# A change to a kernel

A Trainium2 kernel in Tile. Each change is traced through the code before it is run; then its result is given, and at the end why.

## The inputs

From the reference program:

~~~python
D_MODEL = 1024
BATCH = 1
SEQ = 2048
DEPTH = 1
HEAD_DIM = 64
ATT_WIDTH = D_MODEL // 2
N_ATT_HEADS = ATT_WIDTH // HEAD_DIM
DIL_PATTERNS = ((128, 1), (512, 4), (2048, 16))
POOL_WIDTH = D_MODEL - ATT_WIDTH
POOL_WINDOWS = (2, 4, 8, 16)
N_POOL_GROUPS = len(POOL_WINDOWS)
POOL_GROUP_DIM = POOL_WIDTH // N_POOL_GROUPS
IN_WIDTH = 3 * ATT_WIDTH + POOL_WIDTH
MIX_WIDTH = ATT_WIDTH + POOL_WIDTH
D_FF = ((8 * D_MODEL // 3 + 127) // 128) * 128
CONV_WIDTH = 3
PLE_DIM = 256
EPS = 1e-6
kernel_name = "hybrid_dilated_attn_multiscale_pool_block"
_drawn_inputs = setup_inputs
def setup_inputs(seed: int = 0) -> dict:
    key = jax.random.key(seed)
    ks = jax.random.split(key, 20)
    f32 = jnp.float32
    def nrm(k, shape, scale):
        return jax.random.normal(k, shape, f32) * scale
    return {
        "x": nrm(ks[0], (BATCH, SEQ, D_MODEL), 1.0),
        "p": nrm(ks[1], (DEPTH, BATCH, SEQ, PLE_DIM), 1.0),
        "ln_mix": 1.0 + nrm(ks[2], (DEPTH, D_MODEL), 0.02),
        "w_in": nrm(ks[3], (DEPTH, D_MODEL, IN_WIDTH), D_MODEL ** -0.5),
        "pool_w": nrm(ks[4], (DEPTH, N_POOL_GROUPS, POOL_GROUP_DIM, POOL_GROUP_DIM), POOL_GROUP_DIM ** -0.5),
        "pool_scale": 1.0 + nrm(ks[5], (DEPTH, POOL_WIDTH), 0.1),
        "w_out": nrm(ks[6], (DEPTH, MIX_WIDTH, D_MODEL), MIX_WIDTH ** -0.5),
        "ln_ffn": 1.0 + nrm(ks[7], (DEPTH, D_MODEL), 0.02),
        "w_up": nrm(ks[8], (DEPTH, D_MODEL, 2 * D_FF), D_MODEL ** -0.5),
        "conv_w": nrm(ks[9], (DEPTH, CONV_WIDTH, 2 * D_FF), CONV_WIDTH ** -0.5),
        "conv_b": nrm(ks[10], (DEPTH, 2 * D_FF), 0.02),
        "w_down": nrm(ks[11], (DEPTH, D_FF, D_MODEL), D_FF ** -0.5),
        "ln_ple": 1.0 + nrm(ks[12], (DEPTH, D_MODEL), 0.02),
        "w_ple_gate": nrm(ks[13], (DEPTH, D_MODEL, D_MODEL), D_MODEL ** -0.5),
        "w_ple": nrm(ks[14], (DEPTH, PLE_DIM, D_MODEL), PLE_DIM ** -0.5),
        "ln_final": 1.0 + nrm(ks[15], (D_MODEL,), 0.02),
    }
def setup_inputs(seed=0):
    import zlib
    import numpy as np
    out = dict(_drawn_inputs(seed))
    spreads = {}
    factors = {'ln_mix': 4.524, 'ln_ffn': 4.694, 'conv_b': 4.798, 'ln_ple': 8.0, 'ln_final': 2.861}
    for name, (base, spread) in spreads.items():
        noise = np.random.default_rng([zlib.crc32(name.encode()), seed]).standard_normal(out[name].shape)
        drawn = base * np.exp(spread * noise) if base else spread * noise
        out[name] = __import__('jax').numpy.asarray(drawn.astype(out[name].dtype))
    for name, factor in factors.items():
        out[name] = (out[name] * factor).astype(out[name].dtype)
    return out
~~~

## The kernel

This version passes the check below. Parts that the changes do not touch are left out, as marked.

~~~python
import itertools
import math
from contextlib import ExitStack
import concourse.bass as bass
import concourse.tile as tile
from concourse import mybir
from concourse.masks import make_identity
from concourse._compat import with_exitstack
F32 = mybir.dt.float32
F32R = mybir.dt.float32r
AF = mybir.ActivationFunctionType
ALU = mybir.AluOpType
PSUM = bass.MemoryType.PSUM
DRAM = bass.MemoryType.DRAM
P = 128
D = 1024
KD = D // P
S = 2048
H = 8
DH = 64
NPAIR = H // 2
FF = 2816
NF = FF // P
CH = 512
# ... lines 25 to 37 left out
CFG = {"tt": 2, "ee": 2, 'ord': [['B', 0], ['G', 0], ['M', 0], ['h', 2], ['N', 0], ['F', 0], ['nm', 0], ['p', 7], ['o', 8], ['ne', 0], ['V', 6], ['fm', 0], ['l', 2], ['W', 6], ['S', 1], ['fe', 0], ['T', 1]], 'perm': [3, 1, 2, 0], 'fp': [[0], [1], [2], [3]], 'np': [[0, -1], [1], [2], [3]], 'm': [9, 10, 13, 4, 6, 7]}
class Shared:
    pass
def fp(ap):
    return ap.bitcast(F32)
def rdma(nc, dst, src):
    nc.sync.dma_start(fp(dst) if dst.dtype == F32R else dst, fp(src) if src.dtype == F32R else src)
class Ticker:
    def __init__(self):
        self.todo = []
    def later(self, n, fn):
        self.todo.append([n, fn])
    def tick(self):
        due = []
        for e in self.todo:
            e[0] -= 1
            if e[0] <= 0:
                due.append(e)
        for e in due:
            self.todo.remove(e)
            e[1]()
    def flush(self):
        while self.todo:
            self.tick()
def split(nc, hi, lo, src, low=None):
    nc.scalar.copy(hi, src)
    (low or nc.gpsimd).tensor_tensor(lo, src, fp(hi), op=ALU.subtract)
def mm3(nc, ps, wh, wl, ah, al, first, last, again=False):
    nc.tensor.matmul(ps, wh, ah, start=first, stop=False, skip_group_check=again)
    nc.tensor.matmul(ps, wh, al, start=False, stop=False, skip_group_check=again)
    nc.tensor.matmul(ps, wl, ah, start=False, stop=last, skip_group_check=again)
# ... lines 69 to 109 left out
def add_square(nc, pool, acc, src, first, nsq=1, tile=None, eng=None):
# ... lines 111 to 113 left out
    else:
        sq = fp(tile("sq")) if tile else pool.tile([P, CH], F32, tag="sq", bufs=nsq, name="sq")
        if eng:
            eng.tensor_tensor(sq[:, :n], src, src, op=ALU.mult)
        else:
            nc.scalar.activation(sq[:, :n], src, AF.Square)
        nc.vector.tensor_tensor(acc[:, :n], acc[:, :n], sq[:, :n], op=ALU.add)
def normed(nc, g, hi, lo, src, inv, col, eng=None):
    gain = g.vec[:, col : col + 1]
    (eng or nc.vector).tensor_tensor(src, src, inv, op=ALU.mult)
    nc.scalar.activation(hi, src, AF.Copy, scale=gain)
    nc.vector.scalar_tensor_tensor(lo, src, gain, fp(hi), op0=ALU.mult, op1=ALU.subtract)
ACFG = dict(nk=3, sc=5, ml=[[1,3,5,11],[1,3,5,7]], pq=[], ph=[1,2,4,8], fi=1, mn=[1,2],ld=4, lu=2, la=3, a0=1, low=[[[1, 0], [1, 1], [1, 1], [0, 0]], [[0, 0]] * 4, [[0, 0]] * 4], man=("PE", "ACT", "DVE", "POOL"))
EN = dict(PE=mybir.EngineType.PE, ACT=mybir.EngineType.Activation, DVE=mybir.EngineType.DVE, POOL=mybir.EngineType.Pool)
def phase_project(tc, g, xT, w_in, pool_w, rcnt):
# ... lines 129 to 132 left out
    with ExitStack() as ctx:
        wres = ctx.enter_context(tc.tile_pool(name="a_w", bufs=1, reuse_waits="tile"))
        sb = ctx.enter_context(tc.tile_pool(name="a_sb", bufs=1, reuse_waits="tile"))
# ... lines 136 to 147 left out
        def fetch(c, grp, k):
            i = (grp * KD + k) % 3 if c == 0 and grp < 3 else 0
            tag, bufs = (("raw", 3), ("wuh", 3), ("wul", 3))[i]
            raw = sb.tile([P, 512], F32R if i else F32, tag=tag, bufs=bufs, name=f"wr{grp}_{k}")
            raw = fp(raw) if i else raw
            nc.sync.dma_start(raw, w_in[k * P : (k + 1) * P, grp * 512 : (grp + 1) * 512])
            return raw
        def load_w(pool, raw, grp, k, tag, bufs, low=None):
            hi = pool.tile([P, 512], F32R, tag=tag + "h", bufs=bufs, name=f"wh{grp}_{k}")
            lo = pool.tile([P, 512], F32R, tag=tag + "l", bufs=bufs, name=f"wl{grp}_{k}")
# ... lines 158 to 163 left out
        held = {}
        def loads(c):
# ... lines 166 to 169 left out
            for hf in range(2):
                xt = sb.tile([P, 4, CH], F32, tag="x", bufs=2, name=f"x{c}_{hf}")
                m = 2 if c == 0 else 4
                for a in range(0, 4, m):
                    ka = slice(4 * hf + a, 4 * hf + a + m)
# ... lines 175 to 187 left out
        def norm_a(st, k):
            xk = st.xs[k][:, : st.n]
            nc.vector.tensor_tensor(xk, xk, st.inv[:, : st.n], op=ALU.mult)
        def norm_b(st, k):
# ... lines 192 to 194 left out
            st.hn.append((hi[:, :n], lo[:, :n]))
            gain = g.vec[:, V_MIX + k : V_MIX + k + 1]
            nc.scalar.activation(hi[:, :n], st.xs[k][:, :n], AF.Copy, scale=gain)
            st.low = lambda: nc.vector.scalar_tensor_tensor(
                lo[:, :n], st.xs[k][:, :n], gain, fp(hi[:, :n]), op0=ALU.mult, op1=ALU.subtract
# ... lines 200 to 204 left out
        def fetch_to(i):
            while fetched[0] < len(wants) and wants[fetched[0]][0] <= i:
                _, c, grp, k = wants[fetched[0]]
# ... lines 208 to 210 left out
        def ahead(i):
            while done[0] < len(wants) and wants[done[0]][0] <= i:
# ... lines 213 to 217 left out
                raw = raws.pop((c, grp, k))
# ... lines 219 to 230 left out
        for c, (t0, n) in enumerate(chunks):
            cs = slice(t0, t0 + n)
            final = c == len(chunks) - 1
            nxt = None
            for gi, grp in enumerate((0, 1, 2, 3) if not final else (0, 1, 3, 2)):
                if gi == 2 and not final:
                    tk.later(2, lambda st=nxt: scale(st))
                    tk.later(5, lambda st=nxt: spread_(st))
                nt = 4 if grp != 2 else n // P
                ps = [psum.tile([P, CH], F32, tag="b1", name=f"z{c}_{grp}_{j}") for j in range(nt)]
                apart = final and grp == 2
                for k in range(KD if not apart else 0):
# ... lines 243 to 248 left out
                    ah, al = cur.hn[k]
                    for j in range(nt):
                        js = slice(j * P, (j + 1) * P)
                        if grp == 2:
                            mm3(nc, ps[j], ah[:, js], al[:, js], wh, wl, k == 0, k == KD - 1)
                        else:
                            mm3(nc, ps[j][:, :n], wh[:, js], wl[:, js], ah, al, k == 0, k == KD - 1)
                    tk.tick()
# ... lines 257 to 286 left out
                def by_inv():
                    if unscaled:
                        pu = ps[unscaled.pop(0)][:, :n]
                        nc.vector.tensor_tensor(pu, pu, inv, op=ALU.mult)
                by_inv()
                for j in range(nt):
                    if apart:
                        for k in range(KD):
                            js = slice(j * P, (j + 1) * P)
                            ah, al = cur.hn[k]
                            mm3(nc, ps[j], ah[:, js], al[:, js], *held[grp, k], k == 0, k == KD - 1)
                            if k % 4 == 3:
                                tk.tick()
# ... lines 300 to 302 left out
                    if grp == 0:
                        hi, lo = zpair("q", n)
                        nc.scalar.activation(hi, pj, AF.Copy, scale=QSCALE)
                        nc.vector.scalar_tensor_tensor(lo, pj, QSCALE, fp(hi), op0=ALU.mult, op1=ALU.subtract)
                        rdma(nc, g.qh[j][:, cs], hi)
                        rdma(nc, g.ql[j][:, cs], lo)
                    elif grp == 1:
                        hi, lo = (by_residue(z) for z in zpair("k", n))
                        nc.scalar.copy(hi, pr)
                        nc.vector.tensor_tensor(lo, pr, fp(hi), op=ALU.subtract)
                        rdma(nc, residues(g.kk[j][:, 0], t0, n), hi)
                        rdma(nc, residues(g.kk[j][:, 1], t0, n), lo)
                    elif grp == 2:
                        vt = sb.tile([P, H, 2, DH], F32R, tag="vt", bufs=NV, name="vt")
                        pv = ps[j].rearrange("p (h d) -> p h d", h=H)
                        if c == 0:
                            sc = cur.pw[:, j : j + 1]
                            nc.scalar.activation(vt[:, :, 0, :], pv, AF.Copy, scale=sc)
                            nc.vector.scalar_tensor_tensor(
                                vt[:, :, 1, :], pv, sc, fp(vt[:, :, 0, :]), op0=ALU.mult, op1=ALU.subtract
                            )
                        else:
                            nc.scalar.copy(vt[:, :, 0, :], pv)
                            nc.vector.tensor_tensor(vt[:, :, 1, :], pv, fp(vt[:, :, 0, :]), op=ALU.subtract)
                        for dst in (g.vn[t0 // P + j], g.vf[:, t0 // P + j]):
                            (nc.gpsimd if final else nc.sync).dma_start(
                                fp(dst.rearrange("r j h a d -> j r (h a d)")), fp(vt.rearrange("p h a d -> p (h a d)"))
# ... lines 330 to 339 left out
def pool_branch(nc, g, sb, psum, c, q, ps, t0, n, tail, rc, pw_h, pw_l, zpair, final):
    HALO = 15
    w = WINDOWS[q]
    cs = slice(t0, t0 + n)
# ... lines 344 to 351 left out
    def means():
        cur, first, have, i = u, 0, 1, 0
        while have < w:
# ... lines 355 to 357 left out
            eng.tensor_tensor(
                nxt[:, first : HALO + n], cur[:, first : HALO + n], cur[:, first - have : HALO + n - have], op=ALU.add
# ... lines 360 to 363 left out
        if c == 0:
            nc.vector.tensor_tensor(dl[:, :16], dl[:, :16], rc[:, q, :], op=ALU.mult)
            nc.vector.tensor_tensor(dl[:, :16], dl[:, :16], uu[:, :16], op=ALU.subtract)
            nc.vector.scalar_tensor_tensor(dl[:, 16:], dl[:, 16:], 1.0 / w, uu[:, 16:], op0=ALU.mult, op1=ALU.subtract)
        else:
            nc.vector.scalar_tensor_tensor(dl, dl, 1.0 / w, uu, op0=ALU.mult, op1=ALU.subtract)
        dh, dlo = zpair("d", n)
        nc.scalar.copy(dh, dl)
        def rest():
            nc.vector.tensor_tensor(dlo, dl, fp(dh), op=ALU.subtract)
            g.ticker.later(1 if final else ACFG["fi"], lambda: finish(dh, dlo))
        if final:
            rest()
        else:
            g.ticker.later(1, rest)
    def finish(dh, dlo):
        py = psum.tile([P, CH], F32, tag="py", name="py")[:, :n]
        mm3(nc, py, pw_h[:, q, :], pw_l[:, q, :], dh, dlo, True, True)
        sc = g.vec[:, V_PS + q : V_PS + q + 1]
        hi, lo = zpair("m", n)
        def emit():
            nc.scalar.activation(hi, py, AF.Copy, scale=sc)
            nc.vector.scalar_tensor_tensor(lo, py, sc, fp(hi), op0=ALU.mult, op1=ALU.subtract)
            nc.gpsimd.dma_start(fp(g.mh[4 + q][:, cs]), fp(hi))
            nc.gpsimd.dma_start(fp(g.ml[4 + q][:, cs]), fp(lo))
        g.ticker.later(1, emit)
    g.ticker.later(ACFG["ml"][1 if final else 0][q], means)
# ... lines 391 to 399 left out
def phase_attention(tc, g, mx, near_b, far_b):
# ... lines 401 to 403 left out
    with ExitStack() as ctx:
        sb = ctx.enter_context(tc.tile_pool(name="b_sb", bufs=1, reuse_waits="tile"))
        ps_n = ctx.enter_context(tc.tile_pool(name="b_n", bufs=1, space=PSUM, reuse_waits="tile"))
# ... lines 407 to 409 left out
        heads, steps, groups, pairs = {}, {}, {}, {}
        def load_qk(h):
            t = heads[h] = Shared()
            pr, e = h // 2, h % 2
            rows = slice(DH * e, DH * e + DH)
# ... lines 415 to 432 left out
        def load_v(pr, which, q):
            v = sb.tile([P, 4, 2, P], F32R, tag=which, bufs=4, name=f"{which}_{pr}_{q}")
# ... lines 435 to 438 left out
        def begin(s):
            h, n = divmod(s, NQ)
            if s % (2 * NQ) == 0:
                pt = pairs[h // 2] = Shared()
                pt.st1 = mx.tile([P, 2, 2, NQ], F32, tag="st1", bufs=2, name="st1")
                pt.st3 = mx.tile([P, 4, 2, 2, 4], F32, tag="st3", bufs=2, name="st3")
                pt.s1 = mx.tile([P, S], F32, tag="s1", bufs=2, name="s1")
                pt.s3 = mx.tile([P, 4, CH], F32, tag="s3", bufs=2, name="s3")
            st = steps[s] = Shared()
            st.n = n = n - n % 4 + CFG["perm"][n % 4]
            st.t, st.pt, st.e = heads[h], pairs[h // 2], h % 2
# ... lines 450 to 452 left out
            st.ns, st.fs = slice(256 - st.wn, 256), slice(256, 256 + st.wf)
            st.nm1, st.nm3 = st.pt.st1[:, 0, st.e, n : n + 1], st.pt.st3[:, st.r, 0, st.e, st.i : st.i + 1]
            st.d1, st.d3 = st.pt.st1[:, 1, st.e, n : n + 1], st.pt.st3[:, st.r, 1, st.e, st.i : st.i + 1]
            st.tt = sb.tile([P, 768], F32, tag="tt", bufs=CFG["tt"], name="tt")
            st.ee = sb.tile([P, 768], F32, tag="ee", bufs=CFG["ee"], name="ee")
        def far_scores(s):
# ... lines 459 to 462 left out
            cl = slice(st.i * P, (st.i + 1) * P)
            nc.tensor.matmul(st.fv, t.qr[:, st.r, cl], keys, start=True, stop=False)
            nc.tensor.matmul(st.fv, t.qlr[:, st.r, cl], keys, start=False, stop=True)
        def near_scores(s):
            st = steps[s]
            t, n = st.t, st.n
            if s == 0:
                near_bank.append(ps_n.tile([P, CH], F32, tag="n", name="sn"))
            st.nv = near_bank[0][:, (s % 2) * 256 : (s % 2) * 256 + st.wn]
            keys = tokens(t.ks, n) if st.nb == 1 else two_tiles(t.ks, n)
            qs = slice(n * P, (n + 1) * P)
            nc.tensor.matmul(st.nv, t.qhh[:, qs], keys, start=True, stop=False, skip_group_check=True)
            nc.tensor.matmul(st.nv, t.qll[:, qs], keys, start=False, stop=True, skip_group_check=True)
        def near_max(s):
            st = steps[s]
            nc.vector.tensor_tensor_reduce(
                st.tt[:, st.ns], st.nv, st.t.nb[:, 256 - st.wn :], 1.0, BIG, ALU.add, ALU.min, st.nm1
            )
        def far_max(s):
            st = steps[s]
            nc.vector.tensor_tensor_reduce(
                st.tt[:, st.fs], st.fv, st.t.fb[:, 512 - st.wf :], 1.0, BIG, ALU.add, ALU.min, st.nm3
# ... lines 485 to 491 left out
        def turn(s):
# ... lines 493 to 497 left out
            for b in range(2 - st.nb, 2 + st.nf):
                bs = slice(b * P, (b + 1) * P)
# ... lines 500 to 512 left out
        def low(s):
            st = steps.pop(s)
            nc.vector.tensor_tensor(st.dl, st.src, fp(st.dh), op=ALU.subtract)
        def near_pv(gi, kbs, first):
            gr, q0 = groups[gi], 4 * (gi % 4)
            for kb in kbs:
                if q0 + kb < 0:
                    continue
                m0, m1 = max(0, kb), min(3, kb + 1)
                b0, b1 = 4 * m0 + kb + 1, 4 * m1 + kb + 1
                kt = q0 + kb
                for pt in (gr.h, gr.l):
                    nc.tensor.matmul(
                        gr.o[1][:, m0 * P : (m1 + 1) * P],
                        vals[gi // 8, "v1", kt // 4][:, kt % 4, gi // 4 % 2, :],
                        pt[:, b0 : b1 + 1 : 4, :],
                        start=first,
                        stop=False,
                        skip_group_check=True,
                    )
                    first = False
        def far_pv(gi, kbs, first):
            gr = groups[gi]
            for kb in kbs:
                for pt in (gr.h, gr.l):
                    nc.tensor.matmul(
                        gr.o[0][:, kb * P :],
                        vals[gi // 8, "v3", gi % 4][:, kb, gi // 4 % 2, :],
                        pt[:, 6 * kb + 2 : 18 + kb : 5, :],
                        start=first,
                        stop=False,
# ... lines 544 to 550 stand in the diff
            mine = slice(DH * e, DH * e + DH)
            other = slice(DH * (1 - e), DH * (1 - e) + DH)
            return e, mine, other, pt.s1[:, q * CH : (q + 1) * CH] if near else pt.s3[:, q, :]
# ... lines 554 to 573 stand in the diff
            if part % 2 == 0:
                gr.__dict__.setdefault("o", []).append(ps_o.tile([P, CH], F32, tag="o", name="o"))
            if part < 2:
                far_pv(gi, CFG["fp"][2 * part], part == 0)
            else:
                near_pv(gi, CFG["np"][2 * part - 4], part == 2)
        def values_b(v):
            gi, part = v // 4, v % 4
            if part < 2:
                far_pv(gi, CFG["fp"][2 * part + 1], False)
            else:
                near_pv(gi, CFG["np"][2 * part - 3], False)
        def fold(v):
            gi, part = v // 4, v % 4
            if part == 1 and gi < LAST:
                copy_out(nc.scalar.copy, gi, False)
        def folded(v):
            gi, part = v // 4, v % 4
            if part % 2 and gi >= LAST:
                add_out(gi, part == 3)
            elif part == 3:
                copy_out(nc.vector.tensor_copy, gi, True)
            if part == 3:
                groups.pop(gi)
        def stats(s):
            if (s + 1) % (2 * NQ) == 0:
                pr = s // (2 * NQ)
                if pr < NPAIR - 1:
                    mix_stats(nc, g, mx, ps_t, pr, pairs[pr])
                else:
                    last_near(nc, g, mx, ps_t, pairs[pr])
        def mix(s):
            for pr in range(NPAIR - 1):
                d = s - (pr + 1) * 2 * NQ
                if d == 1:
                    mix_stats_store(nc, g, pr, pairs[pr])
                if d == 4:
                    mix_stats_load(nc, g, mx, pr, pairs[pr])
                if d == CFG["m"][0]:
                    mix_lift(nc, g, mx, pairs[pr])
# ... lines 614 to 625 stand in the diff
            nc.vector.tensor_copy(sel[:, c], g.ident[:8, c : 8 : NCH, None].to_broadcast([8, 2, DH]))
        with tc.manual_schedule(engines=set(EN.values())):
            for dst, src in load_qk(0):
                rdma(nc, dst, src)
            for q in range(4):
                for which in ("v3", "v1"):
                    rdma(nc, *load_v(0, which, q))
            queue = []
            stages = {
                "F": far_scores, "N": near_scores, "fm": far_max, "nm": near_max, "fe": far_exp, "ne": near_exp,
                "T": turn, "h": high, "l": low, "V": values, "W": values_b, "S": stats, "M": mix, "o": fold, "p": folded, "B": begin, "G": shifts
            }
            for s in range(NS + 10):
                if s < NS:
# ... lines 640 to 646 stand in the diff
                            rdma(nc, *load_v(pr, *V_STEPS[s - 2 * NQ * (pr - 1)]))
                if s == NS + 2:
                    last_far(nc, g, mx, ps_t, pairs[NPAIR - 1])
                    pieces = pairs[NPAIR - 1].pieces = last_weights(nc, mx, pairs[NPAIR - 1])
                for nm, lag in CFG["ord"]:
                    if 0 <= s - lag < NS or nm in "MG":
                        stages[nm](s - lag)
                for _ in range({NS + 3: 3, NS + 4: 2, NS + 5: 1}.get(s, 0)):
                    next(pieces)
    pairs[NPAIR - 1].sel = sel
    return pairs[NPAIR - 1]
def mix_stats(nc, g, sb, psum, pr, pt):
    tp = psum.tile([P, 1024], F32, tag="t", name="tps")
    nc.tensor.transpose(tp[:64, :P], pt.st1.rearrange("p a e n -> p (a e n)"), g.ident)
    far = tp[:16, CH:].rearrange("p (c r) -> p r c", r=4)
    for r in range(4):
        nc.tensor.transpose(far[:, r, :], pt.st3[:, r].rearrange("p a e i -> p (a e i)"), g.ident)
    sx = sb.tile([64, P], F32, tag="sx", name="sx")
    nc.vector.tensor_copy(sx, tp[:64, :P])
    sy = sb.tile([16, CH], F32, tag="sy", name="sy")
    nc.vector.tensor_copy(sy, tp[:16, CH:])
    pt.sx, pt.sy = sx, sy
def mix_stats_store(nc, g, pr, pt):
# ... lines 670 to 673 left out
    pt.sn = sb.tile([P, 2, 2, 16], F32, tag="sn", name="sn")
    pt.sf = sb.tile([P, 2, 2, 16], F32, tag="sf", name="sf")
# ... lines 676 to 683 left out
def last_near(nc, g, sb, psum, pt):
# ... lines 685 to 692 left out
    pt.near = [sb.tile([16, CH], F32, tag="sy", name="nr")[:8], sb.tile([P, CH], F32, tag="m3", bufs=1, name="nr")[:8]]
    for a in range(2):
        nc.vector.tensor_copy(pt.near[a], near[:8, a * CH : (a + 1) * CH])
def last_far(nc, g, sb, psum, pt):
# ... lines 697 to 701 left out
    pt.far = [sb.tile([8, CH], F32, tag="fr", bufs=2, name="fr") for _ in range(2)]
    for a in range(2):
        nc.scalar.copy(pt.far[a], far[:8, a * CH : (a + 1) * CH])
def last_weights(nc, sb, pt):
    both = (pt.near, pt.far)
    lo = sb.tile([P, CH], F32, tag="m1", bufs=1, name="lo")[:8]
    nc.vector.tensor_tensor(lo, pt.near[0], pt.far[0], op=ALU.min)
    yield
    for mx_, _ in both:
        nc.vector.tensor_tensor(mx_, lo, mx_, op=ALU.subtract)
    yield
    for ex, _ in both:
        nc.scalar.activation(ex, ex, AF.Exp)
    yield
    for ex, dn in both:
        nc.vector.tensor_tensor(dn, ex, dn, op=ALU.mult)
    yield
    nc.vector.tensor_tensor(lo, pt.near[1], pt.far[1], op=ALU.add)
    yield
    nc.vector.reciprocal(lo, lo)
    yield
    pt.w = []
    for ex, _ in both:
        hi, low = (sb.tile([P, CH], F32R, tag=f"wb{y}", bufs=2, name=f"w{y}")[:8] for y in range(2))
        nc.vector.tensor_tensor(ex, ex, lo, op=ALU.mult)
        nc.scalar.copy(hi, ex)
        nc.vector.tensor_tensor(low, ex, fp(hi), op=ALU.subtract)
        pt.w.append((hi, low))
    yield
def last_fetch(nc, ps, pt, c):
# ... lines 732 to 735 left out
    pt.__dict__.setdefault("wb", {})[c] = [ps[:, x * CH : (x + 1) * CH] for x in range(2)]
def mix_lift(nc, g, sb, pt):
    sn, st3 = pt.sn, pt.sf
    lo = sb.tile([P, 2, 16], F32, tag="lo", name="lo")
    nc.vector.tensor_tensor(lo, sn[:, 0], st3[:, 0], op=ALU.min)
    pt.wts = sb.tile([P, 2, 2, 16], F32, tag="wts", name="wts")
    ex = sb.tile([P, 2, 2, 16], F32, tag="ex", name="ex")
    nc.vector.tensor_tensor(ex[:, 0], lo, sn[:, 0], op=ALU.subtract)
    nc.vector.tensor_tensor(ex[:, 1], lo, st3[:, 0], op=ALU.subtract)
    nc.scalar.activation(pt.wts, ex, AF.Exp)
def mix_weights(nc, g, sb, pr, pt):
    sn, st3, wts = pt.sn, pt.sf, pt.wts
    dn = sb.tile([P, 2, 2, 16], F32, tag="dn", name="dn")
    nc.vector.tensor_tensor(dn[:, 0], wts[:, 0], sn[:, 1], op=ALU.mult)
    nc.vector.tensor_tensor(dn[:, 1], wts[:, 1], st3[:, 1], op=ALU.mult)
    nc.vector.tensor_tensor(dn[:, 0], dn[:, 0], dn[:, 1], op=ALU.add)
    rs = sb.tile([P, 2, 16], F32, tag="rs", name="rs")
    nc.vector.reciprocal(rs, dn[:, 0])
    nc.vector.tensor_tensor(wts, wts, rs[:, None, :, :].to_broadcast([P, 2, 2, 16]), op=ALU.mult)
    nc.gpsimd.dma_start(
        g.wd[pr].rearrange("ae (i r) -> i ae r", r=16), wts.rearrange("p a e r -> p (a e) r")
    )
def mix_fetch(nc, g, sb, q, pr, pt, c, bufs=2):
    cs = slice(c * CH, (c + 1) * CH)
    wb = []
    for a in range(2):
        w = sb.tile([P, CH], F32, tag=f"wb{a}", bufs=bufs, name=f"wb{a}")
        q.dma_start(w, g.wd[pr][2 * a : 2 * a + 2, None, cs].to_broadcast([2, DH, CH]))
        wb.append(w)
    pt.__dict__.setdefault("wb", {})[c] = wb
def mix_products(nc, g, sb, eng, pt, c):
    cs = slice(c * CH, (c + 1) * CH)
    wb = pt.wb.pop(c)
    m1 = sb.tile([P, CH], F32, tag="m1", bufs=1, name="m1")
    m3 = sb.tile([P, CH], F32, tag="m3", bufs=1, name="m3")
    eng.tensor_tensor(m1, pt.s1[:, cs], wb[0], op=ALU.mult)
    eng.tensor_tensor(
        m3.rearrange("p (i r) -> p i r", r=4),
        pt.s3.rearrange("p r i -> p i r")[:, c * P : c * P + P, :],
        wb[1].rearrange("p (i r) -> p i r", r=4),
        op=ALU.mult,
# ... lines 777 to 782 stand in the diff
def mix_store(nc, g, sb, eng, q, pr, pt, c):
    cs = slice(c * CH, (c + 1) * CH)
    hi = sb.tile([P, CH], F32R, tag="ah", bufs=3, name="ah")
    lo = sb.tile([P, CH], F32R, tag="al", bufs=3, name="al")
    mix_split(nc, eng, pt, hi, lo)
    def store():
        q.dma_start(fp(g.mh[pr][:, cs]), fp(hi))
        q.dma_start(fp(g.ml[pr][:, cs]), fp(lo))
    return store
def phase_rest(tc, g, mxs, mx, last_pair, xT, pT, w_out, w_up, w_down, w_gate, w_ple, outT):
    nc = tc.nc
    tk = g.ticker
    NW = 5
    with ExitStack() as ctx:
        sb = ctx.enter_context(tc.tile_pool(name="c_sb", bufs=1, reuse_waits="tile"))
        ps = Shared()
        def open_banks(i):
            st = ExitStack()
            ps.two = st.enter_context(tc.tile_pool(name=f"c_ps2{i}", bufs=2, space=PSUM, reuse_waits="tile"))
            ps.one = st.enter_context(tc.tile_pool(name=f"c_ps1{i}", bufs=4, space=PSUM, reuse_waits="tile"))
            return st
        def bank(name):
            return ps.one.tile([P, CH], F32, tag="b1", name=name)
# ... lines 806 to 830 left out
        cb = cctx.enter_context(tc.tile_pool(name="c_c", bufs=1, reuse_waits="tile"))
# ... lines 832 to 841 left out
        with tc.manual_schedule(engines={EN["DVE"], EN["ACT"]}):
            load_wo(ks[0])
            next(last_pair.pieces)
# ... lines 845 to 870 left out
        def sums_t(i, pool=None):
            if i < len(turns):
# ... lines 873 to 880 left out
                eng.tensor_tensor(t13[:, :CH], r0[:, CH:], r0[:, :CH], op=ALU.subtract)
                eng.tensor_tensor(t13[:, CH:], r1[:, :CH], r0[:, CH:], op=ALU.subtract)
                eng.tensor_tensor(r0[:, CH:], r1[:, :CH], t13[:, :CH], op=ALU.subtract)
        def sum_t4(i, pool=None):
            if i < len(turns):
# ... lines 886 to 888 left out
                ts[i].append(t4)
                if half:
                    nc.sync.dma_start(t4, g.td[f][:, 1024 + CH :])
                else:
                    nc.gpsimd.tensor_tensor(t4, r1[:, CH:], r0[:, CH:], op=ALU.subtract)
# ... lines 894 to 914 left out
        OPA, OPB = ("a11", "s2", "s1", "s4"), ("a12", "s3", "a22")
        A = {}
# ... lines 917 to 922 left out
        def split_operand(p, k, t):
            hi, lo = A[p][k]
            nc.scalar.copy(hi, t)
            (nc.gpsimd if k % 2 else nc.vector).tensor_tensor(lo, t, fp(hi), op=ALU.subtract)
        def prepare(half, pool, todo, nnt=6):
# ... lines 928 to 943 left out
            def step(k):
# ... lines 945 to 949 left out
                def norm(q):
# ... lines 951 to 953 left out
                    nc.vector.scalar_tensor_tensor(t[q], t[q], gain, inv[c], op0=ALU.mult, op1=ALU.mult)
                    if half and q == "a22":
                        emit(q, k, t[q])
                def sum_1():
# ... lines 958 to 960 left out
                    s1 = t["s1"] = t["a22"] if half else pool.tile([P, CH], F32, tag="nt", bufs=nnt, name="nt")
                    nc.vector.tensor_tensor(s1, t["a21"], t["a22"], op=ALU.add)
                    emit("s1", k, s1)
                def sum_3():
                    nc.vector.tensor_tensor(t["a21"], t["a11"], t["a21"], op=ALU.subtract)
                    emit("s3", k, t["a21"])
                def sum_2():
                    emit("a12", k, t["a12"])
                    nc.vector.tensor_tensor(t["a11"], t["s1"], t["a11"], op=ALU.subtract)
                    emit("s2", k, t["a11"])
                def sum_4():
                    nc.vector.tensor_tensor(t["a12"], t["a12"], t["a11"], op=ALU.subtract)
# ... lines 973 to 981 left out
        def hn_tiles(c, k):
            hi = hnp.tile([P, CH], F32R, tag="hnh", bufs=16, name=f"hnh{c}_{k}")
            lo = hnp.tile([P, CH], F32R, tag="hnl", bufs=16, name=f"hnl{c}_{k}")
            return hi, lo
        def mix_tiles(c, k):
            mh = cb.tile([P, CH], F32R, tag="m", bufs=16, name=f"mh{c}_{k}")
            ml = cb.tile([P, CH], F32R, tag="m", bufs=16, name=f"ml{c}_{k}")
            return mh, ml
        def load_mix(c, k):
            cs = slice(c * CH, (c + 1) * CH)
            mh, ml = mix_tiles(c, k)
            rdma(nc, mh, g.mh[k][:, cs])
            rdma(nc, ml, g.ml[k][:, cs])
            return mh, ml
        def out_norm(c, acc):
# ... lines 997 to 1000 left out
            tk.later(4, one)
        for c in range(NCH):
            cs = slice(c * CH, (c + 1) * CH)
# ... lines 1004 to 1008 left out
            def part(grp, kk):
                for k in kk:
                    for j in range(4):
                        js = slice((4 * grp + j) * P, (4 * grp + j + 1) * P)
                        mm3(nc, pss[grp][j], wo[k][0][:, js], wo[k][1][:, js], *mix[k], k == ks[0], k == ks[-1])
                    tk.tick()
                    if todo:
                        todo.pop(0)()
            def begin(grp):
                if grp == 0:
                    pss.append([bank(f"o{c}_{j}") for j in range(4)])
                else:
                    two = [bank2(f"o{c}_{4 + 2 * j}") for j in range(2)]
                    pss.append([two[j // 2][:, (j % 2) * CH : (j % 2 + 1) * CH] for j in range(4)])
                for j in range(4):
                    x = cb.tile([P, CH], F32, tag="xh1", bufs=10, name=f"xc{c}")
                    nc.sync.dma_start(x, xT[4 * grp + j, :, cs])
                    xs.append(x)
            squares = itertools.cycle((("sq", 1), ("dg", 2), ("dg", 2)))
            def square_tile(name):
                tag, bufs = next(squares)
                return cb.tile([P, CH], F32R, tag=tag, bufs=bufs, name=name)
            def end(grp):
                for j in range(4):
                    jj = 4 * grp + j
                    nc.vector.tensor_tensor(xs[jj], pss[grp][j], xs[jj], op=ALU.add)
                    nc.scalar.dma_start(g.h1[jj][:, cs], xs[jj])
                    add_square(nc, cb, acc, xs[jj], jj == 0, tile=square_tile)
                    hs.append(xs[jj])
            if c == 0:
                with tc.manual_schedule(engines={EN["DVE"], EN["ACT"]}):
                    def mixed(cc):
                        mix_products(nc, g, mx, nc.vector, last_pair, cc)
# ... lines 1042 to 1044 left out
                        else:
                            stores.append(mix_store(nc, g, mx, nc.vector, nc.sync, NPAIR - 1, last_pair, cc))
# ... lines 1047 to 1049 left out
                    for cc in range(2):
                        last_fetch(nc, bank2("wb"), last_pair, cc)
# ... lines 1052 to 1054 left out
                    last_fetch(nc, bank2("wb"), last_pair, 2)
# ... lines 1056 to 1058 left out
                    last_fetch(nc, bank2("wb"), last_pair, 3)
# ... lines 1060 to 1071 left out
                opa = octx.enter_context(tc.tile_pool(name="c_oa", bufs=1, side="right", reuse_waits="tile"))
# ... lines 1073 to 1097 left out
        while todo:
            todo.pop(0)()
# ... lines 1100 to 1108 left out
        def product(pst, p, i, w, first):
            wh, wl = W.pop((i, w))
            for k in range(HK):
                ksl = slice(k * P, (k + 1) * P)
                ah, al = A[p][k]
                for n, (x, y) in enumerate(((wh, ah), (wh, al), (wl, ah))):
# ... lines 1115 to 1117 left out
            tk.tick()
# ... lines 1119 to 1122 left out
        def conv_b(y, u, f, half):
            n = 1024
            nc.vector.scalar_tensor_tensor(y[:, 1:], u[:, : n - 1], coef(f, 1), y[:, 1:], op0=ALU.mult, op1=ALU.add)
            nc.vector.scalar_tensor_tensor(y[:, 2:], u[:, : n - 2], coef(f, 0), y[:, 2:], op0=ALU.mult, op1=ALU.add)
# ... lines 1127 to 1129 left out
            else:
                nc.vector.scalar_tensor_tensor(y[:, 0:1], hl[:, 1:2], coef(f, 1), y[:, 0:1], op0=ALU.mult, op1=ALU.add)
                nc.vector.scalar_tensor_tensor(y[:, 0:2], hl, coef(f, 0), y[:, 0:2], op0=ALU.mult, op1=ALU.add)
        def add(dst, pst):
            nc.vector.tensor_tensor(dst, dst, pst, op=ALU.add)
        FETCH = (("nt", 4), ("inv", 2))
        FETCH = [(t, n) for t, n in FETCH for _ in range(n)]
        class Refill:
# ... lines 1138 to 1140 left out
            def fetch(self):
                if self.n < len(self.todo):
# ... lines 1143 to 1145 left out
                    t = fp(t) if tag == "dg" else t
                    nc.sync.dma_start(t, g.op[self.half][p][k])
                    self.got.append(t)
                    self.n += 1
            def take(self, n=1):
                for _ in range(n):
# ... lines 1152 to 1160 left out
                    t = self.got.pop(0)
                    nc.scalar.copy(hi, t)
                    nc.vector.tensor_tensor(lo, t, fp(hi), op=ALU.subtract)
                    if m:
                        self.fetch()
        lo_, hi_ = slice(0, CH), slice(CH, 1024)
        units, dacts = {}, {}
        def first_units(n):
            raw = sb.tile([P, 1024], F32, tag="raw", bufs=2, name="rd")[:, :CH]
            nc.sync.dma_start(raw, w_down[n * P : (n + 1) * P, :CH])
            tag = ("a11", "s2", "s1")[n // 2]
            ra = opa.tile([P, CH], F32R, tag=tag, bufs=8, name="ra")
            nc.sync.dma_start(fp(ra), g.oq[0]["a11"][n])
            def rest():
                w = wtile()
                split(nc, w[:, :CH], w[:, CH:], raw, nc.vector)
                ah = opa.tile([P, CH], F32R, tag=tag, bufs=8, name="ah")
                al = opa.tile([P, CH], F32R, tag=tag, bufs=8, name="al")
                split(nc, ah, al, fp(ra), nc.vector)
                units[n] = (w[:, :CH], w[:, CH:]), (ah, al)
# ... lines 1181 to 1183 left out
        sums = []
        def results(pr):
# ... lines 1186 to 1192 left out
            x = fp(fb.tile([P, CH], F32R, tag="dg", bufs=2, name="x"))
            def sums_13():
                nc.vector.tensor_tensor(x, one[:, hi_], two[:, hi_], op=ALU.add)
                keep(half, "s1", q, x)
                nc.vector.tensor_tensor(one[:, hi_], one[:, lo_], one[:, hi_], op=ALU.subtract)
                keep(half, "s3", q, one[:, hi_])
            def sum_2():
                nc.vector.tensor_tensor(x, x, one[:, lo_], op=ALU.subtract)
                keep(half, "s2", q, x)
            def sum_4():
                nc.vector.tensor_tensor(two[:, lo_], two[:, lo_], x, op=ALU.subtract)
                keep(half, "s4", q, two[:, lo_])
            sums.extend([[0, sums_13], [2, sum_2], [4, sum_4]])
        first_f = [None]
        def due_sums():
            for e in sums[:]:
                e[0] -= 1
                if e[0] < 0:
                    sums.remove(e)
                    e[1]()
        def down_sums(q):
            b = []
            for r in (w_down[q * P : (q + 1) * P, :], w_down[(q + NP) * P : (q + NP + 1) * P, :]):
                for x in range(2):
                    t = fb.tile([P, CH], F32, tag="nt", bufs=4, name="nt")
                    nc.gpsimd.dma_start(t, r[:, x * CH : (x + 1) * CH])
                    b.append(t)
            def rest():
                b11, b12, b21, b22 = b
                for n, (o, x, y) in enumerate(((b11, b12, b11), (b12, b22, b12), (b22, b22, b11), (b21, b21, b22))):
                    nc.gpsimd.tensor_tensor(o, x, y, op=ALU.subtract)
                    nc.gpsimd.dma_start(g.dd[q][("t1", "t3", "t2", "t4")[n]], o)
            return rest
        with tc.manual_schedule(engines=set(EN.values())):
# ... lines 1227 to 1235 left out
            for i in range(len(turns) + 1):
# ... lines 1237 to 1259 left out
                def splits(slot):
                    if i == 0:
                        at = {4: (("b11", "t2"),), 5: (("t1", "t3"),), 6: (("b22", "b21"), ("t4",))}
                    else:
                        at = {2: (("b11", "t2"),), 4: (("t1", "t3"),), 6: (("b22", "b21"), ("t4",))}
# ... lines 1265 to 1353 left out
        psd = dctx.enter_context(tc.tile_pool(name="c_psd", bufs=1, space=PSUM, reuse_waits="tile"))
        fd = dctx.enter_context(tc.tile_pool(name="c_fd", bufs=1, reuse_waits="tile"))
# ... lines 1356 to 1372 left out
        def ahead(n):
            while nload[0] < min(n, len(order)):
# ... lines 1375 to 1382 left out
                ah = fd.tile([P, CH], F32R, tag="ah", bufs=7, name="ah")
                al = fd.tile([P, CH], F32R, tag="al", bufs=7, name="al")
# ... lines 1385 to 1397 left out
        for n, (half, x, q) in enumerate(order):
            pa, wb, chain, starts, (row, col) = SEQ[x]
            mine = "AB"[(half + (not chain)) % 2]
            def other(name, half=half):
                return psd.tile([P, CH], F32, tag="AB"[(half + 1) % 2], bufs=4, name=name)
            if q == 0:
# ... lines 1404 to 1408 left out
                if starts:
                    banks[mine] = [psd.tile([P, CH], F32, tag=mine, bufs=4, name="dn") for _ in range(4)]
# ... lines 1411 to 1456 left out
        db = ctx.enter_context(tc.tile_pool(name="c_d", bufs=1, reuse_waits="tile"))
# ... lines 1458 to 1482 left out
        for i, (t0, n, off, row) in enumerate(pieces):
            cs = slice(t0, t0 + n)
# ... lines 1485 to 1503 left out
            def close(j, gp, pl):
                o = j * n % CH
                if o == 0:
                    whole.append(db.tile([P, CH], F32, tag="h3", bufs=11, name="h3"))
# ... lines 1508 to 1566 left out
def tile_layer(ctx, tc, xT, pT, vec, w_in, pool_w, w_out, w_up, w_down, w_gate, w_ple, near_b, far_b, rcnt, outT, upto=9):
# ... lines 1568 to 1581 left out
    right = ctx.enter_context(tc.tile_pool(name="right", bufs=1, side="right"))
# ... lines 1583 to 1593 left out
    g.mh = per(KD, [P, S], F32R, "mh")
    g.ml = per(KD, [P, S], F32R, "ml")
# ... lines 1596 to 1605 left out
    with tc.manual_schedule(engines={mybir.EngineType.PE}):
        with tc.manual_schedule(engines={EN[e] for e in ACFG["man"]}):
            phase_project(tc, g, xT, w_in, pool_w, rcnt)
        if upto > 1:
            mxs = ExitStack()
            mx = mxs.enter_context(tc.tile_pool(name="b_mx", bufs=1, side="right", reuse_waits="tile"))
# ... lines 1612 to 1660 left out
def kernel(**inputs):
# ... lines 1662 to 1667 left out
    for name in _INS:
        a = laid[name]
        arrays[f"in_{name}_dram"] = a
        args.append(nc.dram_tensor(f"in_{name}_dram", a.shape, mybir.dt.from_np(a.dtype), kind="ExternalInput").ap())
# ... lines 1672 to 1676 left out
~~~

## The check

Each version is built for the chip and then run in the instruction-level simulator with its race detector on. The run must end, and the outputs must be finite and agree with the reference within bounds. A version can fail by a data race, a semaphore race, a deadlock, NaN or inf, wrong values, a read of memory that it has not written, or a refusal by the build. The simulator fills memory that was never written with NaN and refuses most reads of bytes that still belong to an earlier tile. Tile gives a tile its slot at its first write; tiles of one tag take their slots in the order in which the code first writes them, while other ready work may be reordered; a deadlock over slots is found when the kernel is built. The race detector takes semaphore waits and drains, with what follows from them, as order. Queue order serves between TensorE's matmuls and transposes, except in the row-tile case below; on another engine it does not order a compute instruction's write after an earlier compute instruction's read, whatever the distance. It also counts as data races, when nothing orders them, two engines on one PSUM bank and 32-partition quadrant, reads included; two matmuls from different row tiles of one tiling mode into one bank and quadrant; and two Pool instructions in which different Q7 cores both read or both write the same 16 partitions, the cores being counted from each operand's start partition. A wait on an engine's compute instruction covers its earlier compute instructions. Most reads of SBUF or PSUM bytes last written under another tensor's name are refused, padding included.

## Change 1, to the kernel above

~~~diff
--- before.py
+++ after.py
@@ -544,7 +544,7 @@
                         skip_group_check=True,
                     )
                     first = False
-        shift = []
+        sums = Ticker()
         def halves(pt, gi, near):
             h, q = divmod(gi, 4)
             e = h % 2
@@ -554,20 +554,18 @@
         def copy_out(copy, gi, near):
             e, mine, other, dst = halves(pairs[gi // 8], gi, near)
             o = groups[gi].o[near]
-            t = sb.tile([P, CH], F32, tag="ev", bufs=4, name="ev") if e else dst
+            t = sb.tile([P, CH], F32, tag="ev", bufs=5, name="ev")
             copy(t, o)
-            if e:
-                nc.sync.dma_start(dst[mine], t[mine])
-            shift.append(lambda: nc.gpsimd.dma_start(dst[mine], t[other], accum_op=ALU.add))
+            nc.sync.dma_start(dst[mine], t[other])
+            sums.later(3, lambda: nc.gpsimd.tensor_tensor(dst[mine], dst[mine], t[mine], op=ALU.add))
         def add_out(gi, near):
             e, mine, other, dst = halves(pairs[gi // 8], gi, near)
             o = groups[gi].o[near]
-            ev = sb.tile([P, CH], F32, tag="ev", bufs=4, name="ev")
+            ev = sb.tile([P, CH], F32, tag="ev", bufs=5, name="ev")
             nc.scalar.copy(ev[mine], o[other])
             nc.vector.tensor_tensor(dst[mine], o[mine], ev[mine], op=ALU.add)
         def shifts(s):
-            while shift:
-                shift.pop(0)()
+            sums.tick()
         def values(v):
             gi, part = v // 4, v % 4
             gr = groups[gi]
@@ -614,12 +612,14 @@
                 if d == CFG["m"][1]:
                     mix_weights(nc, g, mx, pr, pairs[pr])
                 for c in range(NCH):
-                    if d == CFG["m"][2] + CFG["m"][3] * c:
+                    at = d - 13 - (7 if pr < NPAIR - 2 else 5) * c
+                    if at == 0:
                         mix_fetch(nc, g, mx, nc.gpsimd, pr, pairs[pr], c)
-                    if d == CFG["m"][2] + CFG["m"][3] * c + CFG["m"][4]:
-                        mix_products(nc, g, mx, nc.gpsimd, pairs[pr], c)
-                    if d == CFG["m"][2] + CFG["m"][3] * c + CFG["m"][5]:
-                        mix_store(nc, g, mx, nc.gpsimd, nc.gpsimd, pr, pairs[pr], c)()
+                    if at == 6:
+                        ops[pr, c] = mix_steps(nc, g, mx, pr, pairs[pr], c)
+                    if (pr, c) in ops:
+                        next(ops[pr, c], None)
+        ops = {}
         near_bank = []
         sel = mx.tile([8, NCH, 2, DH], F32R, tag="sel", name="sel")
         for c in range(NCH):
@@ -640,7 +640,7 @@
                     h, n = divmod(s, NQ)
                     if n == 1 and h + 1 < H:
                         queue += load_qk(h + 1)
-                    if queue:
+                    if queue and n % 2:
                         rdma(nc, *queue.pop(0))
                     for pr in range(1, NPAIR):
                         if s - 2 * NQ * (pr - 1) in V_STEPS:
@@ -777,6 +777,30 @@
     )
     eng.tensor_tensor(m1, m1, m3, op=ALU.add)
     pt.m1 = m1
+def mix_steps(nc, g, sb, pr, pt, c):
+    cs = slice(c * CH, (c + 1) * CH)
+    wb = pt.wb.pop(c)
+    m1 = sb.tile([P, CH], F32, tag="m1", bufs=1, name="m1")
+    m3 = sb.tile([P, CH], F32, tag="m3", bufs=1, name="m3")
+    nc.gpsimd.tensor_tensor(m1, pt.s1[:, cs], wb[0], op=ALU.mult)
+    yield
+    nc.gpsimd.tensor_tensor(
+        m3.rearrange("p (i r) -> p i r", r=4),
+        pt.s3.rearrange("p r i -> p i r")[:, c * P : c * P + P, :],
+        wb[1].rearrange("p (i r) -> p i r", r=4),
+        op=ALU.mult,
+    )
+    yield
+    nc.gpsimd.tensor_tensor(m1, m1, m3, op=ALU.add)
+    yield
+    hi = sb.tile([P, CH], F32R, tag="ah", bufs=3, name="ah")
+    lo = sb.tile([P, CH], F32R, tag="al", bufs=3, name="al")
+    nc.gpsimd.tensor_copy(hi, m1)
+    nc.gpsimd.dma_start(fp(g.mh[pr][:, cs]), fp(hi))
+    yield
+    nc.gpsimd.tensor_tensor(lo, m1, fp(hi), op=ALU.subtract)
+    nc.gpsimd.dma_start(fp(g.ml[pr][:, cs]), fp(lo))
+    yield
 def mix_split(nc, eng, pt, hi, lo):
     eng.tensor_copy(hi, pt.m1)
     eng.tensor_tensor(lo, pt.m1, fp(hi), op=ALU.subtract)
~~~

### Trace

1. The diff, hunk by hunk.
 - Hunk 1: the list `shift` becomes a `Ticker` named `sums`.
 - Hunk 2: `copy_out` always copies into an "ev" tile (bufs 4 to 5). A sync DMA moves `t[other]` to `dst[mine]`, and a Pool add runs three ticks later. `shifts` becomes one tick per step.
 - Hunk 3: in `mix`, fetch, products and store change from offsets 13/19/20 with stride 4 to a stride of 7 or 5, with a generator in `ops` advanced once per step.
 - Hunk 4: the q/k loads are issued only on odd `n`.
 - Hunk 5: new `mix_steps` spreads products and store over five steps, on tags m1 and m3 (bufs 1) and ah, al (bufs 3).

2. Constants. `st1` is `[P, 2, 2, NQ]` and its transpose fills `tp[:64]`, so NQ = 16. `s // (2 * NQ)` gives the pair and NPAIR = 4, so the steps number 4 × 32 = 128 = NS. The loop runs s = 0..137.

3. `copy_out` values. For e = 1, mine is rows 64..127 and other is rows 0..63: `dst[64:128]` receives `t[0:64]` by DMA, then `t[64:128]` is added. For e = 0 the halves swap. The old sum was the same, and the other rows of dst belong to the other head. Does the Pool add have legal operands? `dst[mine]` and `t[mine]` start on the same partition and both lie in SBUF, which closes legality. The add reads what the DMA wrote under the same tile names, so Tile places the waits.

4. Does the tick come late for the consumer? A near copy of the last group of pair pr has v = 32pr+31 and lag 7, so s = 32pr+38, which is d = 6. "G" stands ahead of "p" in `ord`, so the ticks at d = 7, 8, 9 run it at d = 9. The products start at d = 19. For the last copies below LAST the latest possible group is 31: v = 127, s = 134, add at s = 137, still inside the loop. Closed by `range(NS + 10)`.

5. The "ev" slots: two copies per four steps, each held about three steps, against five slots. Room is ample. The pool total cannot be formed because its other tiles are left out; growth is 2 KiB per partition.

6. Reuse of s1 and s3 (bufs 2). Pair pr+2 first writes s3 at v = 32(pr+2)+1, lag 8, which is d = 41 of pair pr. With stride 7, chunk 3 has `at == 6` at d = 13 + 21 + 6 = 40: s1 is read at 40 and s3 at 41. "M" stands before "o" in `ord`, so the read precedes the new write in code order. For s1 the new write is at d = 42, after the read at 40. Tight, but it fits.

7. The wb tiles (bufs 2). For pr = 0: fetches at d = 13, 20, 27, 34; reads at 19/20, 26/27, 33/34, 40/41. For pr = 2: fetches at 13, 18, 23, 28; reads at 19/20, 24/25, 29/30, 34/35. At most two are alive at a time. The generator pops `pt.wb` at its first `next`, six steps after the fetch.

8. m1 and m3 within one pair. Each generator holds m1 for steps +0..+4 and the next begins at +5 or +7, so bufs 1 suffices between chunks. Across pairs: pr = 1 ends at s = 64 + 44 = 108 and pr = 2 starts at s = 96 + 19 = 115. Closed between chunks.

9. Who else uses these tags in the pool `mx`? `last_near` writes `sb.tile([P, CH], F32, tag="m3", bufs=1, name="nr")[:8]` as `near[1]`, and `last_weights` writes `lo` with `tag="m1", bufs=1`. All three are passed `mx`. When do they run? `stats` has lag 1, and for s − 1 = 127 it calls `last_near` at s = 128. `last_weights` is advanced three times at s = 131, twice at 132, once at 133.

10. Pair 2, stride 5, in steps.
 - Chunk 2: `at == 6` at d = 29, s = 125. m3 is written at 126 and last read at 127 by the add; m1 is last read at 129.
 - Chunk 3: `at == 6` at d = 13 + 15 + 6 = 34, s = 130. m1 is first written at 130, m3 at 131, the add comes at 132, `hi` at 133, `lo` with the last read of m1 at 134.
 
 Before the change, chunk 3's products ran at d = 13 + 12 + 6 = 31, s = 127, and its store at 128, ahead of `last_near` because "M" precedes "S". The new stride moves chunk 3 past that point.

11. Question: can the m3 slot pass from `near[1]` to chunk 3? The m3 first writes in code order are chunk 2 (126), `near[1]` (128), chunk 3 (131, in "M"). Chunk 3's m3 multiply on Pool must therefore wait until `near[1]` is released. Its last readers are pieces 4 and 5 at s = 132: `nc.vector.tensor_tensor(dn, ex, dn, op=ALU.mult)` and `nc.vector.tensor_tensor(lo, pt.near[1], pt.far[1], op=ALU.add)`.

12. What do those pieces need? Piece 1, at the end of s = 131, writes `lo` first, on tag m1. The m1 first writes in code order are chunk 3's m1 (130), then `lo` (131). So `lo` waits for the release of chunk 3's m1, whose last reader is `nc.gpsimd.tensor_tensor(lo, m1, fp(hi), op=ALU.subtract)` at s = 134. That follows `nc.gpsimd.tensor_tensor(m1, m1, m3, op=ALU.add)`, which reads chunk 3's m3.

13. The circle: chunk 3's m3 write waits for `near[1]`'s release; that needs piece 5, which writes `lo`; `lo` needs chunk 3's m1 released; that needs the add over chunk 3's m3. Could another order on the engines break it? No. Every link is either data or a slot of one buffer taken in the code's order of first writes. On DVE the block stands at piece 1, on Pool at the m3 multiply.

14. Remaining place: loads on odd `n` give eight slots per head, at n = 1..15. The length of `load_qk`'s list is in left-out lines, so whether it drains in time is not settled here. `ops` is bound before the first call of `mix`, and `next(..., None)` tolerates exhausted generators.

15. Ranking: the circle over the m1 and m3 slots at s = 130..134 is certain on every schedule and is found when slots are allotted at build, before any simulated value. The forecast is a deadlock.

Verdict before the run: it deadlocks (chance of passing: 3 in 100).

### Result

The version deadlocked.

~~~text
DeadlockException: Deadlock detected!
Tile m3_7688 (needed by I-7698, InstTensorTensor from kernel.py::787) is waiting for a slot of tag 'm3' (without tag= or offset=, a tile's tag is its name) of pool 'b_mx' (bufs=1); all of that tag's slots are held by nr_7658.
Tile lo_7703 (needed by I-7704, InstTensorTensor from kernel.py::708) is waiting for a slot of tag 'm1' of pool 'b_mx' (bufs=1); all of that tag's slots are held by m1_7687.
If the tiles on a line above must be live at the same time, raise bufs= for their tag or give some of them another tag.
  line 1697, in kernel: with tile.TileContext(nc) as tc:
~~~

## Trying a fix

Steps 10 to 13 found it: m3_7688 is chunk 3's m3, held off by nr_7658, `near[1]`; lo_7703 waits for m1_7687. Moving fetches to d = 12 and pair 2's stride to 4 puts chunk 3's add ahead of `last_near` without more space.

~~~diff
--- before.py
+++ after.py
@@ -613,5 +613,5 @@
                     mix_weights(nc, g, mx, pr, pairs[pr])
                 for c in range(NCH):
-                    at = d - 13 - (7 if pr < NPAIR - 2 else 5) * c
+                    at = d - 12 - (7 if pr < NPAIR - 2 else 4) * c
                     if at == 0:
                         mix_fetch(nc, g, mx, nc.gpsimd, pr, pairs[pr], c)
~~~

Pair 2's chunk 3 writes m1 at s = 126, m3 at 127 and adds at 128, where "M" precedes "S"; `lo` follows at 130, before piece 1 at 131. With stride 4 the old chunk's last m1 read still precedes the next write, and wb needs two slots. A hidden fault remains possible: the Pool adds on rows 64..127 use other Q7 cores than the full-tile products. Chance of passing: 66 in 100.

The patched version passed the check.

The pass bears out that the circle is gone: in code order chunk 3 now finishes with m3 before `last_near` takes it; the patched version was not run on a chip. The patch cures the fault. It gives up pair 2's stride of 5 and starts every pair's chunks one step earlier; the five stages stay. The forecast's Q7 worry brought no report. A separate tag for either `near[1]` or `lo` would also open this circle, for more space; that was not run, and whether the pool has the room rests on left-out lines. No hunk is proven alone.

## Why change 1 failed

The rule is Tile's: the slots of one tag go round in the order of the code's first writes, and a deadlock over slots is found at build. Before the change, the stride of 4 put pair 2's last products at s = 127 and their store at 128, ahead of `last_near` and `last_weights` on the two single-slot tags. The stride of 5 starts that chunk at s = 130, so it takes m1 before `lo` but m3 after `near[1]`.

On a chip. The build stops while the instructions are being ordered, so no program exists and nothing reaches a chip.

The trace in hindsight. The forecast of a deadlock was right. Steps 10 to 13 decided it and hold: 13 + 15 + 6 = 34 gives s = 130 for m1 and 131 for m3, and the message names the two waits found there. Steps 5 and 14 rested on left-out lines, for the pool total and for the length of `load_qk`'s list. The pass of the patched version, which keeps the five "ev" slots and the loads on odd `n`, settles both for the check.

To carry over. When a change delays or stretches work that uses tags with few slots, here `bufs=1`, list every other writer of those tags in the same pool and compare the order of first writes per tag; two tags taken in opposite orders by two users that each need both can close a circle.
